# A change to a kernel

A Trainium2 kernel in raw Bass. Each change is traced through the code before it is run; then its result is given, and at the end why.

## The inputs

From the reference program:

~~~python
D_MODEL = 1024
BATCH = 1
SEQ = 256
DEPTH = 2
D_MIX = D_MODEL
D_A = D_MIX // 4
H_A = 4
HD_A = D_A // H_A
CHUNK = 128
D_B = D_MIX // 2
H_B = 4
DH_B = D_B // (2 * H_B)
D_C = D_MIX // 4
G_C = 4
GD_C = D_C // G_C
POOL_WINDOWS = (2, 4, 8, 16)
D_IN = 2 * D_A + 3 * D_B + D_C
Q_BLOCK = 128
NUM_BUCKETS = 32
MAX_EXACT = NUM_BUCKETS // 2
MAX_DISTANCE = 128
D_FF = 2816
N_EXPERTS = 8
TOP_K = 2
D_FF_EXPERT = 3584
N_DENSE = (DEPTH + 1) // 2
N_MOE = DEPTH // 2
ALPHA = (2 * DEPTH) ** 0.25
BETA = (8 * DEPTH) ** -0.25
EPS = 1e-5
F32 = jnp.float32
BRANCH_W = D_MODEL // 2
N_BRANCH = 3
NSA_HEADS = 8
NSA_GROUPS = 2
NSA_HPG = NSA_HEADS // NSA_GROUPS
NSA_DH = BRANCH_W // NSA_HEADS
NSA_KV = NSA_GROUPS * NSA_DH
CMP_BLOCK = 32
CMP_STRIDE = 16
CMP_HIDDEN = 2 * NSA_DH
SEL_BLOCK = 64
SEL_TOPK = 8
WINDOW = 512
RET_HEADS = 4
RET_DV = BRANCH_W // RET_HEADS
RET_DK = RET_DV // 2
RET_CHUNK = 128
ROPE_BASE = 10000.0
CONV_CH = BRANCH_W
CONV_WIDTH = 31
REL_BUCKETS = 32
def setup_inputs(seed=0):
    out = dict(first_inputs(seed))
    for name, value in second_inputs(seed + 1).items():
        if name != "x":
            out[name + "_2"] = value
    return out
def setup_inputs(seed=0):
    import zlib
    import numpy as np
    out = dict(_drawn_inputs(seed))
    spreads = {}
    factors = {'gmlp_bs': 6.241,
     'diff_subln_g': 4.886,
     'cmp_pe_k_2': 3.604,
     'ret_gn_2': 2.932,
     'conv_b_2': 2.988,
     'conv_ln_b_2': 6.472}
    for name, (base, spread) in spreads.items():
        noise = np.random.default_rng([zlib.crc32(name.encode()), seed]).standard_normal(out[name].shape)
        drawn = base * np.exp(spread * noise) if base else spread * noise
        out[name] = jnp.asarray(drawn.astype(out[name].dtype))
    for name, factor in factors.items():
        out[name] = (out[name] * factor).astype(out[name].dtype)
    return out
~~~

## The kernel

This version passes the check below. Parts that the changes do not touch are left out, as marked.

~~~python
import math
import numpy as np
import concourse.bass as bass
from concourse import mybir
from contextlib import ExitStack
F32 = mybir.dt.float32
F32R = mybir.dt.float32r
I32 = mybir.dt.int32
U32 = mybir.dt.uint32
ALU = mybir.AluOpType
ACT = mybir.ActivationFunctionType
AX = mybir.AxisListType
# ... lines 13 to 15 left out
KC = D // P
DEPTH = 2
HEADS1, DH1 = 4, 64
D_FF, N_EXP, D_FFE = 2816, 8, 3584
# ... lines 20 to 37 left out
CAP, FEW = P, P // 2
MANY, LARGE = N_EXP // 2, 2
EXTRA = 2 * SEQ // (P + 1) + 1
ROUNDS = N_EXP + EXTRA
# ... lines 42 to 47 left out
MOE_TILES = D_FFE // 512
def lam_init(layer):
    return 0.8 - 0.6 * math.exp(-0.3 * layer)
def narrow_units(tiles):
    return [2 * width for _, width in tiles for _ in range(KC // 2)]
# ... lines 53 to 92 left out
        used = [0] * len(spans)
# ... lines 94 to 114 left out
    def take(self, k=1):
        self.n += k
        return self.n - k
class Signals:
    def __init__(self, sem, suffix=""):
        self.unit_loaded = [sem(f"unit_loaded{i}{suffix}") for i in range(UNITS + (1 if suffix else 3))]
        self.high_ready = sem("high_ready" + suffix)
        self.low_ready = sem("low_ready" + suffix)
        self.unit_done = sem("unit_done" + suffix)
        self.tile_full = sem("tile_full" + suffix)
        self.tile_evac = sem("tile_evac" + suffix)
        self.sum_full = sem("sum_full" + suffix)
        self.sum_evac = sem("sum_evac" + suffix)
        self.turned_high = sem("turned_high" + suffix)
        self.aux_full = sem("aux_full" + suffix)
        self.aux_evac = [sem(f"aux_evac{i}{suffix}") for i in range(4)]
        self.vec = sem("vec" + suffix)
        self.gated = sem("gated" + suffix)
        self.picked = sem("picked" + suffix)
class Counts:
    def __init__(self):
        self.unit, self.split, self.tile, self.full = Tally(), Tally(), Tally(), Tally()
        self.aux, self.gated, self.picked, self.own = (Tally() for _ in range(4))
        self.turned, self.silu, self.back = Tally(), Tally(), Tally()
        self.raws, self.folded, self.few_turned = Tally(), Tally(), Tally()
        self.sums, self.summed = Tally(), Tally()
PARAMS1, PARAMS2, CMP2, TABLES2, FILLS = 1 + 9 * DEPTH, 4, 4, 4, 5
RING_FULL, CMP_LOAD_AT = UNITS - 1, 12
NORM_STAGE = [1, 2, 4, None, 5, 8, 9, 12, 13]
GAIN_ROW, GAIN_AFTER = [0, 0, 0, 0, 2, 0, 1, 2, 0], [None, 0, 1, 2, None, 4, 4, 4, 5]
EXPERT_CHUNKS, EXPERT_ROWS = EXPERT_COLS // 512, EXPERT_COLS // D
TILE_UNITS, BACK_UNITS = KC // EXPERT_CHUNKS, D_FFE // P // EXPERT_ROWS
TURN_AFTER, TURN_AT, GATHER_AT = 1, 1, 4
MOE_UNITS = 2 * MOE_TILES * TILE_UNITS + BACK_UNITS
PAIRS, PAIR_UNITS = MOE_TILES // 2, 2 * TILE_UNITS
# ... lines 150 to 158 stand in the diff
    if few(r):
        return [(4 * FEW, FEW, column_of(r), False, 0) if r >= N_EXP else (FEW, FEW, column_of(r), False, 1)]
    return [(2 * FEW, CAP, column_of(r), True, 0)] + ([(4 * FEW, FEW, ROUNDS, False, 0)] if r == LARGE else [])
def gathered_lots(r):
    return [lot for q in gathered_by(r) for lot in lots(q)]
def stationary(lot):
    at, cols = lot[0:2]
    first = at - cols if at < 2 * FEW else at
    return slice(first, first + P)
def gather_columns(lots_):
    first, end = min(lot[0] for lot in lots_), max(lot[0] + lot[1] for lot in lots_)
    return slice(first, max(end, first + P))
def outputs_before(r):
    return 2 * r + (2 if r > LARGE else 0)
def few_before(r):
    return sum(few(q) or q == LARGE for q in range(r))
def column_of(r):
    return r if r >= N_EXP else MANY + r // 2 if few(r) else r // 2
def rounds(eng, body, routed, extra, ids=False):
    named = []
    for r in range(N_EXP):
        if r == N_EXP - 1:
            eng.wait_ge(routed, 2)
            active = [eng.value_load(extra[0:1, j:j + 1], min_val=0, max_val=1) for j in range(EXTRA)]
            if ids:
                named += [eng.value_load(extra[0:1, EXTRA + j:EXTRA + j + 1], min_val=0, max_val=N_EXP - 1)
# ... lines 185 to 195 left out
def build(nc, A, out):
    ctx = ExitStack()
    with ctx:
        def sb(name, shape, dt=F32, where=ctx):
            return where.enter_context(nc.sbuf_tensor(name, shape, dt))
# ... lines 201 to 204 left out
        def sem(name):
            return ctx.enter_context(nc.semaphore(name))
        units_, units_low = shared("units", [P, (UNITS + 1) * 1024])
        high_ = sb("high", [P, HIGHS * 1024], F32R)
        def part(v, i, cols=1024):
# ... lines 210 to 239 left out
        ident, triu, before, iota = (consts[:, i * P:(i + 1) * P] for i in range(4))
# ... lines 241 to 256 left out
        with one:
# ... lines 258 to 282 left out
            by_round = sb("by_round", [P, 2 * TB + 1, ROUNDS + 1], where=one)
            rank, gates = (by_round[:, i * TB:(i + 1) * TB, :] for i in range(2))
# ... lines 285 to 304 left out
        x_parts = [x_high, x_low]
        sel_parts = sc_parts[:, :, :, :].rearrange("p b m n -> p b (m n)")
        sel = sel_parts.bitcast(F32)
        ye_high, ye_low = gparts[:, 1024:2048], gparts[:, 2048:3072]
# ... lines 309 to 313 left out
        hide_t = [zparts[:, i * 4096:i * 4096 + D_FFE].rearrange("p (c n) -> p c n", n=CAP) for i in range(2)]
        hide_few = [hide_t[0][:, :, i * FEW:(i + 1) * FEW] for i in range(2)]
# ... lines 316 to 325 left out
        ye, large_ye = gbuf[:, 1024:2048], gain[:, 0, :]
# ... lines 327 to 330 left out
        def large_hidden(chunk, chunks=1):
            return large_rows[chunk // KC][:, chunk % KC:chunk % KC + chunks, :]
        def few_buffers(large, t):
            if large:
                both = large_hidden(4 * t, 4)
# ... lines 336 to 401 left out
        tiles = [ctx.enter_context(nc.psum_tensor(f"tile{i}", [P, 512], F32)) for i in range(4)]
        aux = [ctx.enter_context(nc.psum_tensor(f"aux{i}", [P, 512], F32)) for i in range(4)]
        rows = nc.dram_tensor("bias_rows", (HEADS1 + NSA_H, REACH), F32)
        S = Signals(sem)
# ... lines 406 to 438 left out
        silu_ready = sem("silu_ready")
        ye_high_ready = sem("ye_high_ready")
        ye_ready = sem("ye_ready")
        order_ready = sem("order_ready")
        raw_ready = sem("raw_ready")
# ... lines 444 to 503 left out
        def _(sp):
# ... lines 505 to 533 left out
            def units(r, e, first, last, n=None):
                w1, w3, w2 = matrices(e)
                for m in range(first, last):
                    if m < PAIRED and r != LARGE:
# ... lines 538 to 543 left out
                    elif m < 2 * MOE_TILES * TILE_UNITS:
# ... lines 545 to 550 left out
                    else:
                        r0 = (m - 2 * MOE_TILES * TILE_UNITS) * EXPERT_ROWS * P
# ... lines 553 to 566 left out
            def multiplied(r):
                sp.wait_ge(S.unit_done, len(STREAM1) + (r + 1) * MOE_UNITS)
                sp.wait_ge(ye_ready, outputs_before(r + 1) - 1)
# ... lines 570 to 665 left out
        def _(pe):
# ... lines 667 to 674 left out
            def products(bank, lhs, high, low, start, stop):
                nc.tensor.matmul(bank, lhs[0], high, start=start, stop=False)
                nc.tensor.matmul(bank, lhs[0], low, start=False, stop=False)
                return nc.tensor.matmul(bank, lhs[1], high, start=False, stop=stop)
            def bank_after(bank, evac, value):
# ... lines 680 to 682 left out
                return tiles[bank]
# ... lines 684 to 707 left out
            def by_unit(width, lhs, when=None):
                banks, chunks = {}, 2
                for k in range(KC // chunks):
                    high, low = (v[:, 0:chunks * width].rearrange("p (c n) -> p c n", c=chunks) for v in unit())
                    for b in range(TB):
# ... lines 713 to 716 left out
                        for c in range(chunks):
                            mm = products(banks[b][:, 0:width], lhs(chunks * k + c, b), high[:, c, :], low[:, c, :],
# ... lines 719 to 729 left out
            def wide(units, lhs, between={}, first=0, tail=0, entry=None, early={}):
# ... lines 731 to 738 left out
                for k, b, hs_ in order:
# ... lines 740 to 751 left out
                    for h in hs_:
# ... lines 753 to 755 left out
                        mm = products(tiles[banks[2 * b + h]][:, :], lhs(k, b), high[:, at], low[:, at],
# ... lines 757 to 785 left out
            def keep_busy(times, tile=0, width=2 * P):
                if tile in freed:
                    pe.wait_ge(*freed[tile])
                for _ in range(times):
                    nc.tensor.matmul(tiles[tile][:, 0:width], ident, consts[:, 0:width], start=True, stop=True)
# ... lines 791 to 796 left out
            def enter(src, stage, turned=False):
# ... lines 798 to 803 left out
                for b in range(TB):
                    bank = tile_bank()
                    for k in range(KC // chunks):
# ... lines 807 to 811 left out
                        for c in range(chunks):
                            mm = products(bank[:, :], lhs_act(chunks * k + c, b), high[:, c, :], low[:, c, :],
# ... lines 814 to 853 left out
            for l in range(DEPTH):
# ... lines 855 to 962 left out
                if l == 0:
                    def turn_hidden(t, width):
                        pe.wait_ge(S.gated, C.gated.take() + 1)
                        turned_at["hidden", C.gated.n] = C.aux.n
# ... lines 967 to 969 left out
                else:
# ... lines 971 to 983 left out
                    second, bank = aux_bank(), aux_bank()
                    route(bank, 0, 0)
                    turn_half(x, 1, 1, 4, second)
# ... lines 987 to 1000 left out
                    def gather(parts, chosen, lots_):
                        columns = gather_columns(lots_)
                        width = columns.stop - columns.start
                        pe.wait_ge(S.picked, C.picked.take() + 1)
                        for j in range(4):
                            for part in parts:
                                bank = aux_bank()
                                for i in range(2):
                                    at = slice((2 * j + i) * P, (2 * j + i + 1) * P)
                                    for b in range(TB):
                                        mm = nc.tensor.matmul(bank[:, i * width:(i + 1) * width], part[:, b, at],
                                                              chosen[:, b, columns], start=(b == 0),
                                                              stop=(b == TB - 1))
                                mm.then_inc(S.aux_full, 1)
# ... lines 1015 to 1025 left out
                    def scatter(r):
                        if few(r):
                            parts = [(sel_t, ye_high), (sel_t, ye_low)]
                        else:
                            parts = [(sel_whole, ye)] + ([(sel_whole_few, large_ye)] if r == LARGE else [])
# ... lines 1031 to 1037 left out
                    def scatter_last(r):
                        pe.wait_ge(ye_ready, outputs_before(r))
                        scatter(r - 1)
                    def turn_hidden_e(t):
                        pe.wait_ge(S.gated, C.gated.take() + 1)
                        turn([hs_e[:, t % 2, i * P:(i + 1) * P] for i in range(4)])
                    def fold_hidden(t, large=False):
                        done = C.raws.take() - t
                        pe.wait_ge(raw_ready, 2 * (done + (t + 1 if large else min(2 * (t // 2 + 1), MOE_TILES))))
# ... lines 1047 to 1067 left out
                    def pair_e(banks, xg_t, arrived=None, meanwhile=None):
                        for k in range(PAIR_UNITS):
# ... lines 1070 to 1072 left out
                            for t, bank in enumerate(banks):
                                at = slice(t * 512, (t + 1) * 512)
                                for c in range(2):
                                    at_k = 2 * k + c
                                    mm = products(bank[:, :], [part[:, at_k, :] for part in xg_t],
                                                  high[:, c, at], low[:, c, at], at_k == 0, at_k == KC - 1)
                            mm.then_inc(S.unit_done, 1)
                            if meanwhile:
                                meanwhile(k)
                    def tile_few(bank, both):
                        for k in range(TILE_UNITS):
                            high, low = unit()
                            for c in range(EXPERT_CHUNKS):
                                at = slice((c % 2) * 512, (c % 2 + 1) * 512)
                                at_k = EXPERT_CHUNKS * k + c
                                nc.tensor.matmul(bank[:, :], both[:, at_k, :], high[:, c // 2, at],
                                                 start=at_k == 0, stop=False)
                                mm = nc.tensor.matmul(bank[:, :], both[:, at_k, :], low[:, c // 2, at],
                                                      start=False, stop=at_k == KC - 1)
                            mm.then_inc(S.unit_done, 1)
                    def tile_e(bank, xg_t):
                        for k in range(TILE_UNITS):
                            high, low = unit()
                            for c in range(EXPERT_CHUNKS):
                                at = slice((c % 2) * 512, (c % 2 + 1) * 512)
                                at_k = EXPERT_CHUNKS * k + c
                                mm = products(bank[:, :], [part[:, at_k, :] for part in xg_t],
                                              high[:, c // 2, at], low[:, c // 2, at],
                                              at_k == 0, at_k == KC - 1)
                            mm.then_inc(S.unit_done, 1)
                    def few_tokens(r):
# ... lines 1104 to 1110 stand in the diff
                                    scatter_last(r)
                                if k == TURN_AFTER and pair > 0:
                                    fold_hidden(2 * pair - 2)
                                    fold_hidden(2 * pair - 1)
                                if k == PAIR_UNITS - 1 and pair == 0:
                                    turn_gates(r)
                            pair_few(tiles[0:2], both, meanwhile)
                            pair_few(tiles[2:4], both)
                        tile_few(tiles[0], both)
                        fold_hidden(MOE_TILES - 3)
                        fold_hidden(MOE_TILES - 2)
                        tile_few(tiles[1], both)
                        lows = MOE_TILES * few_before(r)
                        pe.wait_ge(few_low, lows + MOE_TILES - 3)
                        for k in range(BACK_UNITS):
                            if k == TURN_AT:
                                fold_hidden(MOE_TILES - 1)
                            if k == GATHER_AT and gathers(r):
                                gather(x_parts, sel_parts, gathered_lots(r))
                            if k == BACK_UNITS - 6:
                                pe.wait_ge(few_low, lows + MOE_TILES - 2)
                            if k == BACK_UNITS - 4:
                                pe.wait_ge(few_low, lows + MOE_TILES - 1)
                            if k == BACK_UNITS - 2:
                                pe.wait_ge(few_low, lows + MOE_TILES)
                            high, low = unit()
                            for h in range(2):
                                at = slice(h * 512, (h + 1) * 512)
                                for c in range(EXPERT_ROWS):
                                    chunk = EXPERT_ROWS * k + c
                                    both_h = hide_t[0][:, chunk, :]
                                    nc.tensor.matmul(tiles[2 + h][:, :], both_h, high[:, c, at],
                                                     start=chunk == 0, stop=False)
                                    mm = nc.tensor.matmul(tiles[2 + h][:, :], both_h, low[:, c, at],
                                                          start=False, stop=chunk == D_FFE // P - 1)
                                if k == BACK_UNITS - 1 and h == 0:
                                    mm.then_inc(S.tile_full, 1)
                            mm.then_inc(S.unit_done, 1)
                    def products_few(bank, both, at_k, high, low, chunks):
                        nc.tensor.matmul(bank[:, :], both, high, start=at_k == 0, stop=False)
                        return nc.tensor.matmul(bank[:, :], both, low, start=False, stop=at_k == chunks - 1)
                    def many_tokens_e(r):
# ... lines 1153 to 1157 left out
                        def first_rows(bank, weights, k):
                            for c in range(EXPERT_CHUNKS):
                                at_k, high, low = columns(weights, k, c)
                                products(bank[:, :], [part[:, at_k, :] for part in gathered_many], high, low,
                                         at_k == 0, at_k == KC - 1)
                        def other_rows(bank, weights, k):
                            for c in range(EXPERT_CHUNKS):
                                at_k, high, low = columns(weights, k, c)
                                mm = products_few(bank, both[:, at_k, :], at_k, high, low, KC)
                            mm.then_inc(S.unit_done, 1)
                        def turn_both(t):
                            turned_e[t] = C.aux.n
                            turn_hidden_e(t)
                            fold_hidden(t, True)
                        lows, raws = MOE_TILES * few_before(r), 2 * C.raws.n
                        aux_done()
                        for t in range(MOE_TILES):
                            if t == 0:
                                weights = []
                                for k in range(TILE_UNITS):
                                    weights.append(unit())
                                    first_rows(tiles[0], weights[k], k)
                                pe.wait_ge(ye_ready, outputs_before(r))
                                for k in range(TILE_UNITS):
                                    other_rows(tiles[2], weights[k], k)
                                scatter_last(r)
                                turn_gates(r)
                            else:
                                pe.wait_ge(silu_ready, MOE_TILES * (r - few_before(r)) + t)
                                pe.wait_ge(raw_ready, raws + 2 * t - 1)
                                for k in range(TILE_UNITS):
                                    weights = unit()
                                    first_rows(tiles[0], weights, k)
                                    other_rows(tiles[2], weights, k)
                                turn_both(t - 1)
                            for k in range(TILE_UNITS):
# ... lines 1194 to 1204 stand in the diff
                                pe.wait_ge(few_low, lows + t + 1)
                            high, low = unit()
                            last = k == BACK_UNITS - 1
                            for h in range(2):
# ... lines 1209 to 1223 stand in the diff
                                    mm.then_inc(S.tile_full, 1)
                            mm.then_inc(S.unit_done, 1)
                    def expert(r, _):
                        if r == LARGE:
                            return many_tokens_e(r)
                        if few(r):
                            return few_tokens(r)
                        if r > 0:
                            aux_done()
                        for pair in range(PAIRS):
                            def meanwhile(k):
                                if k == TURN_AFTER and pair == 0 and r > 0:
                                    scatter_last(r)
                                if k == TURN_AFTER and pair > 0:
                                    turn_hidden_e(2 * pair - 2)
                                    turn_hidden_e(2 * pair - 1)
                                if k == PAIR_UNITS - 1 and pair == 0:
                                    turn_gates(r)
                            pair_e(tiles[0:2], gathered_many, C.aux.n - 4 if (r, pair) == (0, 0) else None, meanwhile)
                            pair_e(tiles[2:4], gathered_many)
                        tile_e(tiles[0], gathered_many)
                        turn_hidden_e(MOE_TILES - 3)
                        turn_hidden_e(MOE_TILES - 2)
                        tile_e(tiles[1], gathered_many)
                        turned = C.aux.n
                        evacuated_to(turned - 2)
                        for k in range(BACK_UNITS):
                            if k == TURN_AT:
                                turn_hidden_e(MOE_TILES - 1)
                            if k == GATHER_AT and gathers(r):
                                if r == 0:
                                    pe.wait_ge(x_split, TB)
                                gather(x_parts, sel_parts, gathered_lots(r))
                            if k == BACK_UNITS - 6:
                                evacuated_to(turned - 1)
                            if k == BACK_UNITS - 4:
                                evacuated_to(turned)
                            if k == BACK_UNITS - 2:
                                evacuated_to(turned + 1)
                            high, low = unit()
                            for h in range(2):
                                at = slice(h * 512, (h + 1) * 512)
                                for c in range(EXPERT_ROWS):
                                    chunk = EXPERT_ROWS * k + c
                                    mm = products(tiles[2 + h][:, :], [part[:, chunk, :] for part in hide_t],
                                                  high[:, c, at], low[:, c, at],
                                                  chunk == 0, chunk == D_FFE // P - 1)
                                if k == BACK_UNITS - 1 and h == 0:
# ... lines 1272 to 1274 left out
                    gather([x], sel, lots(0))
# ... lines 1276 to 1281 left out
            for l in range(DEPTH):
# ... lines 1283 to 1482 left out
                def turn_hidden2(t, width):
                    pe.wait_ge(gated2, C.gated.take() + 1)
                    turned_at["hidden2", C.gated.n] = C.aux.n
# ... lines 1486 to 1490 left out
        def _(act):
# ... lines 1492 to 1495 left out
            def ahead(limit):
                while C.split.n < limit:
# ... lines 1498 to 1503 left out
                    nc.scalar.activation(high_slot(SG[0], n) if wide_ else high_slot(SG[0], n)[:, 0:cols],
                                         halves(weights) if wide_ else weights[:, 0:cols],
                                         ACT.Copy).then_inc(SG[0].high_ready, 1)
            def idle():
                ahead(min(C.unit.n + HIGHS, END[0]))
            def used(units, lead=HIGHS - 1):
                C.unit.take(units)
                if expert_unit(SG[0], C.unit.n - 1) >= 0:
                    lead = EXPERT_LEAD
                ahead(min(C.unit.n + lead, END[0]))
            def evac(dst, closes, func=ACT.Copy, width=512, scale=1.0, also=None, units=None):
# ... lines 1515 to 1519 left out
                if also:
                    also(tiles[n % 4])
                nc.scalar.activation(dst, tiles[n % 4][:, 0:width], func, scale=scale).then_inc(SG[0].tile_evac, 1)
            def high_of(dst, k):
# ... lines 1524 to 1526 left out
                nc.scalar.activation(dst, aux[k % 4][0:p, 0:n * m].rearrange("p (n m) -> p n m", n=n),
                                     ACT.Copy).then_inc(SG[0].turned_high, 1)
# ... lines 1529 to 1540 left out
            def evac_tile(dst, func=ACT.Copy, width=512, scale=1.0, also=None):
# ... lines 1542 to 1544 left out
            class Later:
                def __init__(self, tiles_):
                    self.tiles, self.begun, self.done = tiles_, C.unit.n, 0
                def go_on(self, units, lead=HIGHS - 1):
                    for _ in range(units):
                        used(1, lead)
                        if (C.unit.n - self.begun) % (KC // 2) == 0:
                            dst, func, width, scale, also = self.tiles[self.done]
# ... lines 1553 to 1580 left out
            def turn_in(dst, n):
                p, k, m = dst.shape
                act.wait_ge(SG[0].aux_full, n + 1)
                nc.scalar.activation(dst, aux[n % 4][0:64 if p == 64 else p, 0:k * m].rearrange("p (n m) -> p n m", n=k),
                                     ACT.Copy).then_inc(SG[0].aux_evac[n % 4], 1)
# ... lines 1586 to 1589 left out
            for l in range(DEPTH):
                def tile1(t):
                    width = TILES1[t][1]
                    return lambda b: z[:, t, b, 0:width], ACT.Gelu if t == 0 else ACT.Copy, width, lambda b: 1.0, None
# ... lines 1594 to 1614 left out
                if l == 0:
                    highs_entered(True, 1)
                    tiles_, done = sum(map(len, FF_PARTS)), 0
                    for part in FF_PARTS:
                        back = sum(width for _, width in part) // P
                        for t, (_, width) in enumerate(part):
                            evac_tile(lambda b: hs[:, t % 2, b, 0:width], ACT.Silu, width)
                            evac_tile(lambda b: hu[:, t % 2, b, 0:width], ACT.Copy, width)
# ... lines 1623 to 1629 left out
                else:
                    END[0] += EXPERT_LEAD
                    ahead(END[0] - 2)
                    for part, whole in ((before_r, before), (ones_r, ones[:, :])):
                        nc.scalar.activation(part, whole, ACT.Copy).then_inc(rank_parts, 1)
# ... lines 1635 to 1641 left out
                    for b in range(TB):
                        nc.scalar.activation(x_high[:, b, :], x[:, b, :], ACT.Copy).then_inc(x_high_ready, 1)
                    def highs_gathered(lots_):
                        for j in range(4):
                            n = C.aux.take()
                            act.wait_ge(S.aux_full, n + 1)
                            for lot in lots_:
                                nc.scalar.activation(gathered(lot)[0][:, 2 * j:2 * j + 2, :],
                                                     gathered_bank(aux[n % 4], lots_, lot),
                                                     ACT.Copy).then_inc(S.turned_high, 1)
                    def parts_gathered(lots_):
                        for j in range(4):
                            for i in range(2):
                                n = C.aux.take()
                                act.wait_ge(S.aux_full, n + 1)
                                for lot in lots_:
                                    ins = nc.scalar.activation(gathered(lot)[i][:, 2 * j:2 * j + 2, :],
                                                               gathered_bank(aux[n % 4], lots_, lot), ACT.Copy)
                                ins.then_inc(S.aux_evac[n % 4], 1)
                    def gates_in(r):
                        for lot, halves_, whole, g in zip(lots(r), (sel_t, sel_t_few), (sel_whole, sel_whole_few),
# ... lines 1663 to 1666 left out
                            nc.scalar.activation(halves_ if few(r) else whole,
                                                 bank[:, 0:SEQ].rearrange("p (b n) -> p b n", b=TB), ACT.Copy)
                            nc.scalar.activation(g, bank[:, SEQ:SEQ + 1], ACT.Copy).then_inc(S.aux_evac[n % 4], 1)
                    def raw_out(t, m, bank, large=False):
                        nc.scalar.activation(few_buffers(large, t)[0][:, m, :], tiles[bank][:, :],
                                             ACT.Copy).then_inc(raw_ready, 1)
# ... lines 1673 to 1679 left out
                    def high_few(t, n, large=False):
                        act.wait_ge(S.aux_evac[n % 4], n // 4 + 1)
                        _, product, hidden = few_buffers(large, t)
                        nc.scalar.activation(hidden[0], product, ACT.Copy).then_inc(few_high, 1)
                    def few_tokens(r):
# ... lines 1685 to 1698 left out
                            used(1)
                            if pair > 0:
                                for t in (t0 - 2, t0 - 1):
                                    high_few(t, folded[t])
                            used(PAIR_UNITS - 1)
                            act.wait_ge(S.unit_done, C.unit.n)
                            raw_out(t0, 1, 2)
                            raw_out(t1, 1, 3)
                        used(TILE_UNITS)
                        last = MOE_TILES - 1
                        for t in (last - 2, last - 1):
                            folded[t] = silu_few(t)
                        act.wait_ge(S.unit_done, C.unit.n)
                        raw_out(last, 0, 0)
                        used(TILE_UNITS)
                        for t in (last - 2, last - 1):
                            high_few(t, folded[t])
                        act.wait_ge(S.unit_done, C.unit.n)
                        raw_out(last, 1, 1)
                        used(TURN_AT)
                        folded[last] = silu_few(last)
                        used(GATHER_AT - TURN_AT)
                        high_few(last, folded[last])
                        if gathers(r):
                            parts_gathered(gathered_lots(r))
                        used(BACK_UNITS - GATHER_AT)
# ... lines 1725 to 1736 stand in the diff
                    def hidden_high(t):
                        high_of(hide_t[0][:, 4 * t:4 * t + 4, :], C.aux.take())
                    def many_tokens_e(r):
                        folded = {}
                        scattered = C.aux.take(4) + 4
                        for t in range(MOE_TILES):
                            used(TILE_UNITS)
                            act.wait_ge(S.unit_done, C.unit.n)
                            silu_out(t, 0)
                            if t == 0:
                                gates_in(r)
                                act.wait_ge(S.aux_full, scattered)
                            else:
                                hidden_high(t - 1)
                                folded[t - 1] = silu_few(t - 1, True)
                            raw_out(t, 0, 2, True)
                            used(TILE_UNITS)
                            if t > 0:
# ... lines 1755 to 1769 stand in the diff
                        END[0] = C.unit.n + MOE_UNITS + (EXPERT_LEAD if r < N_EXP - 1 else 0)
                        if r == LARGE:
                            return many_tokens_e(r)
                        if few(r):
                            return few_tokens(r)
                        if few(r):
                            return few_tokens(r)
                        if r > 0:
                            C.aux.take(4)
                        for pair in range(PAIRS):
                            t0, t1 = 2 * pair, 2 * pair + 1
                            used(TURN_AFTER + 1)
                            if pair > 0:
                                hidden_high(t0 - 2)
                                hidden_high(t0 - 1)
                            used(PAIR_UNITS - TURN_AFTER - 1)
                            if pair == 0:
                                gates_in(r)
                            act.wait_ge(S.unit_done, C.unit.n)
                            silu_out(t0, 0)
                            silu_out(t1, 1)
                            used(PAIR_UNITS)
                        used(TILE_UNITS)
                        last = MOE_TILES - 1
                        hidden_high(last - 2)
                        hidden_high(last - 1)
# ... lines 1796 to 1798 left out
                        used(TURN_AT)
                        hidden_high(last)
                        used(GATHER_AT - TURN_AT)
                        if gathers(r):
                            parts_gathered(gathered_lots(r))
                        used(BACK_UNITS - GATHER_AT)
# ... lines 1805 to 1811 left out
            for l in range(DEPTH):
# ... lines 1813 to 1815 left out
                def tile2(t):
                    dst = z[:, t, :, :] if t < 8 else sig[t - 8]
                    if t == 2:
                        return (lambda b: dst[:, b, 0:256], ACT.Copy, 256, by_row,
                                lambda b: lambda bank: nc.scalar.activation(
                                    gates2[:, b, :], bank[:, 256:280], ACT.Sigmoid, scale=by_row(b)))
                    func = ACT.Sigmoid if t >= 7 and t != 8 else ACT.Copy
# ... lines 1823 to 1850 left out
                nc.scalar.activation(k_twice[64:128, :, :], k_twice[0:64, :, :], ACT.Copy).then_inc(k_doubled, 1)
# ... lines 1852 to 1909 left out
            for b in range(TB):
                act.wait_ge(last_gained, b + 1)
                act.wait_ge(rstd_ready, LAST_RSTD + b)
                nc.scalar.activation(nat[:, b, 0:512], nat[:, b, 0:512], ACT.Copy,
                                     scale=rs_out[:, b:b + 1]).then_inc(last_scaled[0], 1)
        @block.gpsimd
        def _(pool):
# ... lines 1917 to 1940 left out
            for l in range(DEPTH):
# ... lines 1942 to 1945 left out
                if l == 1:
                    pool.wait_ge(S.unit_done, len(STREAM1) + (LARGE + 2) * MOE_UNITS)
# ... lines 1948 to 1962 left out
        def _(dve):
# ... lines 1964 to 2000 left out
            def summed(b, h):
# ... lines 2002 to 2007 left out
                return tiles[(first + 2 * b + h) % 4][:, :], slice(h * 512, (h + 1) * 512)
# ... lines 2009 to 2024 left out
            def used(units, lead=HIGHS - 1):
                C.unit.take(units)
                split(min(C.unit.n + lead, len(STREAM[0])))
# ... lines 2028 to 2099 left out
            def layer_norm(norm, factor, between=None, long_tail=False):
# ... lines 2101 to 2104 left out
                if between:
                    add_with_stats(1, 0, factor)
                    second = ask_block(1, add_with_stats(1, 1, factor))
                    half_in(0, 0)
                    normal_block(1, x, second)
# ... lines 2110 to 2112 left out
                else:
# ... lines 2114 to 2118 left out
                    second = ask_block(1, add_with_stats(1, 1, factor))
                    half_in(0, 1)
                    normal_block(1, x, second)
# ... lines 2122 to 2181 left out
            for l in range(DEPTH):
# ... lines 2183 to 2350 left out
                if l == 0:
                    def hidden_in(t, width):
                        lows_of(hid1_t, 4 * t, width // P)
                    for i, part in enumerate(FF_PARTS):
                        back = sum(width for _, width in part) // P
                        for t, (_, width) in enumerate(part):
# ... lines 2357 to 2360 left out
                            V.tensor_tensor(g, g, hu[:, t % 2, :, 0:width], ALU.mult).then_inc(S.gated, 1)
                            C.gated.n += 1
# ... lines 2363 to 2404 left out
            def find_order():
# ... lines 2406 to 2419 left out
                large = column_of(LARGE)
                V.tensor_copy(gates[:, :, ROUNDS:ROUNDS + 1], gates[:, :, large:large + 1])
                step(V.tensor_scalar(rank[:, :, ROUNDS:ROUNDS + 1], rank[:, :, large:large + 1], float(-CAP), None,
                                     ALU.add))
            def find_extra():
# ... lines 2425 to 2428 left out
                large = column_of(LARGE)
# ... lines 2430 to 2444 left out
                V.tensor_tensor(by_flag[:, 0:TB], rank[:, :, 0:N_EXP].unsqueeze(2).broadcast_to(flags),
# ... lines 2446 to 2455 left out
                V.tensor_tensor(rank[:, :, N_EXP:ROUNDS], extra_of[:, 0:TB, :], over(seen[:, 1, :], TB), ALU.add)
                V.tensor_copy(gates[:, :, N_EXP:ROUNDS], extra_of[:, TB:2 * TB, :])
# ... lines 2458 to 2460 left out
            def choose(lots_, ranks):
                for lot in lots_:
                    cols, col = lot[1:3]
                    for b in range(TB):
                        rows_ = sel_parts[:, b, stationary(lot)].rearrange("p (i n) -> p i n", n=cols)
                        ins = V.tensor_scalar(rows_, over(iota[:, 0:cols], P // cols), ranks[:, b, col:col + 1], None,
                                              ALU.is_equal)
                ins.then_inc(S.picked, 1)
# ... lines 2469 to 2480 left out
            def expert(r, _):
                start = C.unit.take(MOE_UNITS)
                second = start + MOE_TILES * 2 * TILE_UNITS
                end = start + MOE_UNITS + (EXPERT_LEAD if r < N_EXP - 1 else 0)
                def hidden_low(t):
                    low_of([part[:, 4 * t:4 * t + 4, :] for part in hide_t])
                def splits(done):
                    split(min(done + EXPERT_LEAD, end))
                large = r == LARGE
# ... lines 2490 to 2498 left out
                def few_tokens():
                    splits(start + TURN_AFTER + 1)
                    for b in range(TB):
                        add_back(b)
                    splits(start + PAIR_UNITS)
                    C.aux.take()
                    for pair in range(1, PAIRS):
                        before_ = start + 2 * pair * PAIR_UNITS
                        splits(before_ + TURN_AFTER + 1)
                        product_few(2 * pair - 2)
                        product_few(2 * pair - 1)
                        splits(before_ + PAIR_UNITS + 1)
                        low_few(2 * pair - 2)
                        low_few(2 * pair - 1)
                    last = MOE_TILES - 1
                    splits(start + PAIRED + TILE_UNITS)
                    product_few(last - 2)
                    product_few(last - 1)
                    if gathers(r):
                        choose(gathered_lots(r), rank)
                    splits(second)
                    low_few(last - 2)
                    low_few(last - 1)
                    splits(second + TURN_AT)
                    product_few(last)
                    splits(second + GATHER_AT)
                    low_few(last)
                    if gathers(r):
                        C.aux.take(8)
                    split(end)
                    back_low()
                def back_low():
                    for h in range(2):
                        dve.wait_ge(ye_high_ready, C.back.take() + 1)
                        at = slice(h * 512, (h + 1) * 512)
                        V.scalar_tensor_tensor(ye_low[:, at], tiles[2 + h][:, :], gate, ye_high[:, at],
                                               ALU.mult, ALU.subtract).then_inc(ye_ready, 1)
                def gate_hidden(t, bank):
                    dve.wait_ge(silu_ready, C.silu.take() + 1)
                    V.tensor_tensor(hs_e[:, t % 2, :], hs_e[:, t % 2, :], tiles[bank][:, :],
                                    ALU.mult).then_inc(S.gated, 1)
                def many_tokens_e():
                    splits(start + TILE_UNITS)
                    for b in range(TB):
                        add_back(b)
                    C.aux.take(2)
                    for t in range(MOE_TILES):
                        if t > 0:
                            splits(start + 2 * t * TILE_UNITS + TILE_UNITS)
                            hidden_low(t - 1)
                            product_few(t - 1)
# ... lines 2550 to 2563 stand in the diff
                    return many_tokens_e()
                if few(r):
                    return few_tokens()
                if r > 0:
                    splits(start + TURN_AFTER + 1)
                    for b in range(TB):
                        add_back(b)
                for pair in range(PAIRS):
                    before_ = start + 2 * pair * PAIR_UNITS
                    if pair > 0:
                        splits(before_ + TURN_AFTER + 1)
                        hidden_low(2 * pair - 2)
                        hidden_low(2 * pair - 1)
                    else:
                        splits(before_ + PAIR_UNITS)
                        C.aux.take()
                    splits(before_ + 2 * PAIR_UNITS)
                    dve.wait_ge(S.unit_done, before_ + 2 * PAIR_UNITS)
                    gate_hidden(2 * pair, 2)
                    gate_hidden(2 * pair + 1, 3)
                    if (r, pair) == (0, 0):
                        V.tensor_scalar(acc[:, :, :], x[:, :, :], ALPHA, None, ALU.mult)
                    if (r, pair) == (0, 1):
                        find_order()
                    if (r, pair) == (4, 1):
                        find_extra()
                    if r == 0 and pair > 0:
# ... lines 2591 to 2593 left out
                last = MOE_TILES - 1
                splits(start + PAIRED + TILE_UNITS)
                hidden_low(last - 2)
                hidden_low(last - 1)
                splits(second)
                dve.wait_ge(S.unit_done, second)
                gate_hidden(last, 1)
                if gathers(r):
                    choose(gathered_lots(r), rank)
                splits(second + TURN_AT)
                hidden_low(last)
                splits(second + GATHER_AT)
                if gathers(r):
# ... lines 2607 to 2609 left out
            choose(lots(0), rank_of)
# ... lines 2611 to 2987 left out
~~~

## The check

Each version is built for the chip and then run in the instruction-level simulator with its race detector on. The run must end, and the outputs must be finite and agree with the reference within bounds. A version can fail by a data race, a semaphore race, a deadlock, NaN or inf, wrong values, a read of memory that it has not written, or a refusal by the build. The simulator fills memory that was never written with NaN and refuses most reads of bytes that still belong to an earlier tile. The race detector takes semaphore waits and drains, with what follows from them, as order. Queue order serves between TensorE's matmuls and transposes, except in the row-tile case below; on another engine it does not order a compute instruction's write after an earlier compute instruction's read, whatever the distance. It also counts as data races, when nothing orders them, two engines on one PSUM bank and 32-partition quadrant, reads included; two matmuls from different row tiles of one tiling mode into one bank and quadrant; and two Pool instructions in which different Q7 cores both read or both write the same 16 partitions, the cores being counted from each operand's start partition. A wait on an engine's compute instruction covers its earlier compute instructions. Most reads of SBUF or PSUM bytes last written under another tensor's name are refused, padding included.

## Change 1, to the kernel above

~~~diff
--- before.py
+++ after.py
@@ -150,9 +150,9 @@
 PAIRED = 2 * PAIRS * PAIR_UNITS
 assert MOE_UNITS % EXPERT_UNITS == 0
 def gathers(r):
-    return r % 2 == 0 if r < N_EXP else r < ROUNDS - 1
+    return r == 0 or few(r) and r < ROUNDS - 1
 def gathered_by(r):
-    return [r + 1, r + 2] if r < N_EXP and gathers(r) else [r + 1] if gathers(r) else []
+    return [r + 1, r + 2] if 0 < r < N_EXP - 1 and gathers(r) else [r + 1] if gathers(r) else []
 def few(r):
     return r % 2 == 1 or r >= N_EXP
 def lots(r):
@@ -1104,7 +1104,7 @@
                         both = gathered_few[lots(r)[0][4]]
                         aux_done()
                         if r - 1 == LARGE:
-                            pe.wait_ge(ye_ready, outputs_before(r) - 2)
+                            pe.wait_ge(ye_ready, outputs_before(r) - 1)
                         for pair in range(PAIRS):
                             def meanwhile(k):
                                 if k == TURN_AFTER and pair == 0:
@@ -1194,11 +1194,13 @@
                                 weights = unit()
                                 first_rows(tiles[1], weights, k)
                                 other_rows(tiles[3], weights, k)
-                        gather(x_parts, sel_parts, gathered_lots(r))
-                        turn_both(MOE_TILES - 1)
                         evacuated(turned_e[MOE_TILES - 3])
                         pe.wait_ge(few_low, lows + MOE_TILES - 2)
+                        pe.wait_ge(silu_ready, MOE_TILES * (r - few_before(r) + 1))
+                        pe.wait_ge(raw_ready, raws + 2 * MOE_TILES - 1)
                         for k in range(BACK_UNITS):
+                            if k == TURN_AT:
+                                turn_both(MOE_TILES - 1)
                             if k in (BACK_UNITS - 4, BACK_UNITS - 2):
                                 t = k // 2
                                 evacuated(turned_e[t])
@@ -1209,15 +1211,18 @@
                                 at = slice(h * 512, (h + 1) * 512)
                                 for c in range(EXPERT_ROWS):
                                     chunk = EXPERT_ROWS * k + c
-                                    mm = products_few(tiles[h], large_hidden(chunk)[:, 0, :], chunk, high[:, c, at],
+                                    mm = products_few(tiles[2 * h], large_hidden(chunk)[:, 0, :], chunk, high[:, c, at],
                                                       low[:, c, at], D_FFE // P)
                                 if last:
                                     mm.then_inc(S.tile_full, 1)
+                            if k == 0:
+                                pe.wait_ge(S.gated, C.gated.n + 1)
+                                pe.wait_ge(raw_ready, raws + 2 * MOE_TILES)
                             for h in range(2):
                                 at = slice(h * 512, (h + 1) * 512)
                                 for c in range(EXPERT_ROWS):
                                     chunk = EXPERT_ROWS * k + c
-                                    mm = products(tiles[2 + h][:, :], [part[:, chunk, :] for part in hide_t],
+                                    mm = products(tiles[2 * h + 1][:, :], [part[:, chunk, :] for part in hide_t],
                                                   high[:, c, at], low[:, c, at],
                                                   chunk == 0, chunk == D_FFE // P - 1)
                                 if last and h == 0:
@@ -1725,12 +1730,13 @@
                         back_out(r)
                     def back_out(r):
                         for h in range(2):
+                            bank = 2 * h + 1 if r == LARGE else 2 + h
                             if h == 0:
                                 act.wait_ge(S.tile_full, C.full.take() + 1)
                             else:
                                 act.wait_ge(S.unit_done, C.unit.n)
                             at = slice(h * 512, (h + 1) * 512)
-                            nc.scalar.activation((ye_high if few(r) else ye)[:, at], tiles[2 + h][:, :], ACT.Copy,
+                            nc.scalar.activation((ye_high if few(r) else ye)[:, at], tiles[bank][:, :], ACT.Copy,
                                                  scale=gate).then_inc(ye_high_ready if few(r) else ye_ready, 1)
                     def silu_out(t, bank):
                         nc.scalar.activation(hs_e[:, t % 2, :], tiles[bank][:, :], ACT.Silu).then_inc(silu_ready, 1)
@@ -1755,15 +1761,15 @@
                                 high_few(t - 1, folded[t - 1], True)
                             act.wait_ge(S.unit_done, C.unit.n)
                             raw_out(t, 1, 3, True)
-                        parts_gathered(gathered_lots(r))
+                        used(TURN_AT)
                         hidden_high(t)
                         folded[t] = silu_few(t, True)
-                        used(TURN_AT)
+                        used(1)
                         high_few(t, folded[t], True)
-                        used(BACK_UNITS - TURN_AT)
+                        used(BACK_UNITS - TURN_AT - 1)
                         for h in range(2):
                             act.wait_ge(S.tile_full, C.full.take() + 1)
-                            nc.scalar.activation(large_ye[:, h * 512:(h + 1) * 512], tiles[h][:, :], ACT.Copy,
+                            nc.scalar.activation(large_ye[:, h * 512:(h + 1) * 512], tiles[2 * h][:, :], ACT.Copy,
                                                  scale=gate_few).then_inc(ye_ready, 1)
                         back_out(r)
                     def expert(r, _):
@@ -2550,14 +2556,12 @@
                         splits(start + (2 * t + 2) * TILE_UNITS)
                         if t > 0:
                             low_few(t - 1)
-                        if t == MOE_TILES - 1:
-                            choose(gathered_lots(r), rank)
                         dve.wait_ge(S.unit_done, start + (2 * t + 2) * TILE_UNITS)
                         gate_hidden(t, 1)
-                    C.aux.take(8)
+                    splits(second + TURN_AT)
                     hidden_low(t)
                     product_few(t)
-                    splits(second + TURN_AT)
+                    splits(second + TURN_AT + 1)
                     low_few(t)
                     split(end)
                 if large:
~~~

### Trace

1. Hunks, in order.
 - `gathers`, `gathered_by`: which rounds choose and gather, hence the `sel` columns, aux counts, `gathered_few` and `gathered_many`.
 - `few_tokens` on PE: the `ye_ready` wait after LARGE goes from -2 to -1.
 - `many_tokens_e` on PE: the gather goes; `turn_both(6)` moves to `k == TURN_AT`; new waits on `silu_ready` and `raw_ready`.
 - Back products: few part to `tiles[0]`, `tiles[2]`; large part to `tiles[1]`, `tiles[3]`; waits on `S.gated` and `raw_ready` inside k=0.
 - ACT `back_out`: bank `2 * h + 1` for LARGE.
 - ACT `many_tokens_e`: no `parts_gathered`, reordered tail, `large_ye` from `tiles[2 * h]`.
 - DVE `many_tokens_e`: no `choose`, no `C.aux.take(8)`, reordered tail.

2. Constants. KC=8 and D_FFE=3584 give MOE_TILES=7 and 28 chunks. The slice `high[:, c // 2, at]` and 1024-wide rows fit EXPERT_CHUNKS=4, EXPERT_ROWS=2, so TILE_UNITS=2, BACK_UNITS=14, MOE_UNITS=42. EXTRA is 512//129+1=4, so ROUNDS=12.

3. Schedule of gathers. Round 0 gathers [1]; 1 gathers [2,3]; 3 gathers [4,5]; 5 gathers [6,7]; 7 gathers [8], since `0 < r < N_EXP - 1` fails at 7; 8 to 10 gather the next; 11 gathers none. Rounds 1 to 11 are each gathered once, before use. Rounds 2, 4 and 6 gather nothing. The general PE, ACT and DVE paths guard with `gathers(r)`, and the large path loses gather, `parts_gathered`, `choose` and `take(8)` together. Picked and aux tallies agree.

4. Are the `sel` columns written before being read? Round 0's lot is (64,64): `gather_columns` gives 64:192. `stationary` writes 0:128, and 128:192 holds the choice of `lots(0)`, made through `sel_parts`. Those outputs belong to no lot. Round 1's lots are (128,128), (256,64), (64,64): columns 64:320, width 256, two halves fill 512 columns exactly. The choices write 128:256, 256:384 and 0:128. Round 7 reads 256:384, just written. Closed.

5. Is a selection overwritten before `turn_gates`? Round 3's selection in 0:128 is written in round 1 after that round's `turn_gates(1)` in pair 0. DVE's `product_few(last - 2)` precedes `choose`; its body is left out, but it consumes folded aux data which PE produces after the transposes. Round 2 turns 128:384, leaving 0:128 for round 3. Round 3 chooses [4,5] only late. Round 7 chooses 256:384, away from its own 0:128. Closed.

6. Are `rank` columns ready? `find_order` runs at (0,1) and sets `rank[..., ROUNDS]`; the round 1 choice follows on DVE. `find_extra` runs at (4,1), before round 7's choice of column 8. Fine.

7. Does round 1 overwrite its own `gathered_few[1]` when gathering round 3? `parts_gathered` waits `aux_full` of a gather at k=4 of the back part, issued after `tile_few(tiles[1], both)`. Matmuls complete in program order, as the Trainium skill's TensorE page says, and the check lets a wait cover earlier instructions. The reads are over. The same holds for `gathered_many`, last read in round 0. Readers in rounds 2 and 4 start with `aux_done()`.

8. `gathered_few[1]` now stays live through rounds 2, 4 and 6. Could another buffer alias it? Formerly round 2 filled it before the back part read `large_hidden` and `hide_t`, and it lived through round 3; so it shares no bytes with those parts then live. An alias with scratch such as `hs_e` or `sel_whole` would rest on left-out lines. Nothing printed shows one.

9. Back part of round 2, banks at t=6. Tile 0 is read by `silu_out(6, 0)`, tile 2 by `raw_out(6, 0, 2, True)`, tile 1 by `gate_hidden(6, 1)`, tile 3 by `raw_out(6, 1, 3, True)`. At k=0 the few products first write 0 and 2. `few_before(2)` is 1, so the silu wait is 7*(2-1+1)=14: seven from round 0 and seven here. In the loop, tile t waits 7+t for silu t-1, so 14 continues it. `raws + 13` is raw (6,0), matching the loop's `2 * t - 1`. Both banks are free.

10. Then tile 1 needs `S.gated`. After `turn_both(5)` six gates of this round are taken, so `C.gated.n + 1` is the seventh, `gate_hidden(6, 1)`. `raws + 14` is raw (6,1). Both waits stand before the first write of tiles 1 and 3. `turn_hidden_e(6)` later takes the same gated value, which is harmless.

11. Can those waits inside k=0 deadlock? ACT's `raw_out(6, 1)` waits for units up to `second` only, incremented by `other_rows` before the back part. Its `high_few(5)` needs DVE's `product_few(5)`, whose fold was issued at t=6. DVE's `gate_hidden(6, 1)` waits the same unit. Neither needs k=0 finished. The waits before k=0 ask for tile 4's lows and `few_low` at `lows + 5`; DVE issues those before gate 6. Closed.

12. Tail order. PE at k=1 turns then folds tile 6. ACT does `used(1)`, `hidden_high`, `silu_few`, `used(1)`, `high_few`; DVE does `splits(second + 1)`, `hidden_low`, `product_few`, `splits(second + 2)`, `low_few`. Aux order is turn then fold on all three. PE needs tile 5's data at k=10 and tile 6's at k=12; chunks 0 to 19 before that are tiles 0 to 4. `turned_e[6]` is set at k=1, before its use at k=12. Splitting two units ahead waits for no more than ordinary unit completions, and PE turns and folds tile 6 already at k=1. No cycle.

13. Evacuation. At k=13 the few h=0 and h=1 and the large h=0 give three `tile_full` counts. ACT takes them in that order, reading `tiles[0]`, `tiles[2]`, `tiles[1]`, then `tiles[3]` after `unit_done`. ACT reads tile 0 while PE writes 2, then 1 and 3: distinct banks throughout, and none is rewritten in the round. The large lhs `hide_t` pairs with `gate`, the few one with `gate_few`. Correct values.

14. Round 3 entry. `outputs_before(3)` is 8; round 2's evacuations bring `ye_ready` to 5, 6, 7, 8 for tiles 0, 2, 1, 3. The wait is 7, so tiles 0 and 1 are free for `pair_few(tiles[0:2])`. Tile 3 is first written by the second pair, after `scatter_last(3)` at k=1 waits 8. The old -2 would leave tile 1 open; the new -1 closes it.

15. Operands keep their shapes and memories and nothing new is allocated. The riskiest new access is the write of tiles 1 and 3 in the middle of unit k=0, closed by `pe.wait_ge(S.gated, C.gated.n + 1)` and `pe.wait_ge(raw_ready, raws + 2 * MOE_TILES)`. The remaining doubt is the longer life of `gathered_few[1]` against unseen aliases. No fault was found; the forecast is a pass.

Verdict before the run: it passes the check (chance of passing: 84 in 100).

### Result

The version passed the check. It also gave the right result on a Trainium2 chip.

## Why change 1 passed

A near version failed with a data race:

~~~text
PsumBankConflict: PSUM bank conflict (core 0): PE WRITE(tile0) and the earlier Activation READ(tile0) both use PSUM bank 0, partitions 0-31, and nothing orders them: the earlier instruction is Activation instruction #486 and engine PE is only synchronized with Activation instructions through #485.
Prior Instruction I-18984 : ACT Activation wait:S[unit_done]>=236 out=[dt.float32@gbuf_set:[[5120, 128], [1, 512]]] in=[dt.float32@tile0_set:[[512, 128], [1, 512]], 0, 1, 0] func=ActivationFunctionType.Silu  update:S[silu_ready]++1
[cut]
~~~

From that version to this one:

~~~diff
--- before.py
+++ after.py
@@ -1197,4 +1197,6 @@
                         evacuated(turned_e[MOE_TILES - 3])
                         pe.wait_ge(few_low, lows + MOE_TILES - 2)
+                        pe.wait_ge(silu_ready, MOE_TILES * (r - few_before(r) + 1))
+                        pe.wait_ge(raw_ready, raws + 2 * MOE_TILES - 1)
                         for k in range(BACK_UNITS):
                             if k == TURN_AT:
@@ -1215,5 +1217,5 @@
                                     mm.then_inc(S.tile_full, 1)
                             if k == 0:
-                                pe.wait_ge(S.gated, MOE_TILES * (r - few_before(r) + 1))
+                                pe.wait_ge(S.gated, C.gated.n + 1)
                                 pe.wait_ge(raw_ready, raws + 2 * MOE_TILES)
                             for h in range(2):
~~~

The weak point is the start of the back products in the LARGE round. `turn_both(MOE_TILES - 1)` used to stand before them, and its waits on `S.gated` and `raw_ready` covered ACT's and DVE's last reads. With it moved to `k == TURN_AT`, the first few product overwrites `tiles[0]` at k=0, so new waits must replace it.

`silu_ready` at 14 is the seventh silu of this round. `raw_ready` at `raws + 2 * MOE_TILES - 1` is `raw_out(6, 0, 2, True)`, which ACT issues after that silu; it frees `tiles[2]` and, since a wait covers earlier instructions, `tiles[0]` too.

The near version lacks both lines. Its message names PE's write of tile0 against ACT's Silu read #486, with PE synchronized only through #485. The wait of `fold_hidden(5, True)` for tile 5's second raw copy does not reach that read: in ACT's order the copy is followed by `used(TILE_UNITS)` and only then by `silu_out(6, 0)`. #485 is probably one of the copies that `used` issues, of which PE learns through DVE's `low_ready`; this is inferred, since the body of `unit` is not printed.

The near version's gated wait also differs: 14 forgets the `S.gated` increments of layer 0. Round 0's seven and this round's six make 13 before any of those, so 14 does not prove `gate_hidden(6, 1)` done; `C.gated.n + 1` does. That second weakness was not run by itself. The deciding rule is the checker's: two engines on one bank and quadrant need order. The Trainium skill's PSUM page says the same of the hardware.

The trace in hindsight. The forecast was right. Steps 9 and 10 decided it: 7*(2-1+1)=14 for the silu, `raws + 13` for tiles 0 and 2, the seventh gate of the round and `raws + 14` for tiles 1 and 3. Step 14 recounts too: `outputs_before(3)` is 8, the wait is 7, and at 7 tiles 0, 2 and 1 are evacuated. Step 8 rested on left-out buffer lines and step 5 on the unseen body of `product_few`; step 2 inferred `EXPERT_COLS`. The passing run settles for the checker the alias doubt on `gathered_few[1]`, and the chip result agrees. Step 15 ranked tiles 1 and 3 as riskiest; the near run failed at tile 0, which step 9 had closed.

To carry over. When a block whose waits also freed PSUM banks is moved later, list each bank the next matmuls overwrite and find a wait on its last reader before the first write. For a semaphore shared with earlier phases, count the target from the running tally, not from this phase alone.
